# A change to a kernel

A Trainium2 kernel in Tile. Each change is traced through the code before it is run; then its result is given, and at the end why.

## The inputs

From the reference program:

~~~python
D_MODEL = 1024
BATCH = 1
SEQ = 512
DEPTH = 1
N_HEADS = 8
HEAD_DIM = 128
ATTN_WIDTH = N_HEADS * HEAD_DIM
ROPE_THETA = 10000.0
IDX_HEADS = 8
IDX_DIM = 64
IDX_TOPK_MAX = 256
Q_BLOCK = 32
SGU_GROUPS = 8
SGU_WIDTH = 1024
SGU_GROUP_DIM = SGU_WIDTH // SGU_GROUPS
CHUNK = 128
N_GROUPS = 4
EXPERTS_PER_GROUP = 8
N_EXPERTS = N_GROUPS * EXPERTS_PER_GROUP
TOP_K_INNER = 2
D_EXPERT = 256
NORM_EPS = 1e-6
SPLIT_SIZES = (ATTN_WIDTH, ATTN_WIDTH, ATTN_WIDTH,
               IDX_HEADS * IDX_DIM, IDX_DIM, IDX_HEADS,
               SGU_WIDTH, SGU_WIDTH,
               D_MODEL, D_MODEL)
D_IN_PROJ = sum(SPLIT_SIZES)
N_META = 16
BLOCK = 128
LEAD_PAD = BLOCK - N_META
SB_HEAD_DIM = 64
SB_WIDTH = D_MODEL // 2
SB_HEADS = SB_WIDTH // SB_HEAD_DIM
HG_HEAD_DIM = 128
HG_WIDTH = D_MODEL - SB_WIDTH
HG_HEADS = HG_WIDTH // HG_HEAD_DIM
MIX_WIDTH = SB_WIDTH + HG_WIDTH
IN_SPLITS = [SB_WIDTH, SB_WIDTH, SB_WIDTH, HG_WIDTH, HG_WIDTH, HG_WIDTH, HG_WIDTH]
EPS = 1e-6
def setup_inputs(seed=0):
    out = dict(first_inputs(seed))
    for name, value in second_inputs(seed + 1).items():
        if name != "x":
            out[name + "_2"] = value
    return out
def setup_inputs(seed=0):
    import zlib
    import numpy as np
    out = dict(_drawn_inputs(seed))
    spreads = {}
    factors = {'sgu_norm_g': 3.725,
     'b_router_group': 2.747,
     'sb_gain_2': 10.021,
     'hg_gain_2': 17.275,
     'b_router_group_2': 14.6,
     'b_router_expert_2': 24.56,
     'g_final_2': 7.452,
     'b_router_expert': 6.842,
     'g_ffn_2': 5.787}
    for name, (base, spread) in spreads.items():
        noise = np.random.default_rng([zlib.crc32(name.encode()), seed]).standard_normal(out[name].shape)
        drawn = base * np.exp(spread * noise) if base else spread * noise
        out[name] = __import__('jax').numpy.asarray(drawn.astype(out[name].dtype))
    for name, factor in factors.items():
        out[name] = (out[name] * factor).astype(out[name].dtype)
    return out
~~~

## The kernel

This version passes the check below. Parts that the changes do not touch are left out, as marked.

~~~python
import itertools
from contextlib import ExitStack
import numpy as np
import concourse.bass as bass
import concourse.tile as tile
from concourse import mybir
from concourse._compat import with_exitstack
F32 = mybir.dt.float32
F32R = mybir.dt.float32r
BF16 = mybir.dt.bfloat16
I32 = mybir.dt.int32
U32 = mybir.dt.uint32
# ... lines 13 to 17 left out
T = 512
D = 1024
NT = T // 128
KD = D // 128
# ... lines 22 to 39 left out
def after(K, x, y):
    K.tc.add_manual_dep(x.ins, y.ins.name, mybir.DependencyInfo(mybir.DependencyClass.NoSync,
                                                                mybir.DependencyReason.DATA), reason="order")
def position_gap(K, pool, behind=None):
# ... lines 44 to 49 left out
def rsqrt(K, pool, a, n, name, keep=None):
# ... lines 51 to 54 left out
    nc.vector.tensor_scalar(sh, a.bitcast(I32), 1, None, op0=ALU.logical_shift_right)
# ... lines 56 to 82 left out
    def __init__(self, K, pool, nr=4, nb=3):
        self.K, self.pool, self.nr, self.nb = K, pool, nr, nb
# ... lines 85 to 116 left out
    def tile(self, shape, dt, name, tag=None, bufs=None):
        return self.pool.tile(shape, dt, name=name, tag=self.tag, bufs=self.n)
# ... lines 119 to 131 left out
def proj_col(K, W, acc_pool, src, c0, xh, xl, evac, nb=4):
# ... lines 133 to 144 left out
def proj_tok2(K, W, acc_pool, src, c0, xh, xl, evac, extra=None):
# ... lines 146 to 160 left out
def proj_col2(K, W, acc_pool, src, c0, xh, xl, evac, ws=()):
# ... lines 162 to 174 left out
    K.nc.scalar.activation(junk, x, AF.Square, accum_out=out)
def transpose_split(K, work, psp, x_of, r, gainT, hi, lo, name, nps=4, tag="ps"):
    nc = K.nc
    dg = work.tile([128, NT, 128], F32, name=name + "dg")
# ... lines 179 to 181 left out
        ps = psp.tile([128, NT, 128], F32, name=f"{name}p{k}", tag=tag, bufs=nps)
# ... lines 183 to 191 left out
    pss = [psp.tile([128, NT, 128], F32, name=f"{name}p{k}") for k in range(KD)]
# ... lines 193 to 202 left out
    ps = psp.tile([128, NT, 128], F32, name=name + "al")
    for t in range(NT):
        dg = work.tile([128, 512], F32, name=f"{name}dg{t}", tag="rpa", bufs=2)[:, 0:128]
# ... lines 206 to 236 left out
    K.cos = pool.tile([128, NT, 64], F32, name="cos")
    K.sin = pool.tile([128, NT, 64], F32, name="sin")
    K.nsin = pool.tile([128, NT, 64], F32, name="nsin")
    nc.scalar.activation(K.sin, rs, AF.Sin)
    nc.scalar.activation(K.cos, rc, AF.Sin)
def rope(K, work, src, t, heads, half, name, out=None):
# ... lines 243 to 247 left out
    s4 = src.rearrange("p (h two d) -> p h two d", two=2, d=half)
# ... lines 249 to 269 left out
        self.tiles, self.n, self.i = tiles, n, 0
# ... lines 271 to 273 left out
        per = self.n // len(self.tiles)
# ... lines 275 to 277 left out
        self.of, self.i = tile_, 0
    def tile(self, shape, dt, **kw):
        c = self.i % self.of.shape[1]
        self.i += 1
        return self.of[:, c:c + 1].bitcast(dt)
def dense1(K, tc, A, later=None, router=None, dump=None):
# ... lines 284 to 288 left out
    def P(name, stack=st, **kw):
        return stack.enter_context(tc.tile_pool(name=name, bufs=1, reuse_waits="tile", **kw))
    with st:
        cst = P("d1c")
        wp = P("d1w")
        small = st.enter_context(tc.tile_pool(name="d1s", bufs=2, reuse_waits="tile"))
# ... lines 295 to 303 left out
        with tc.tile_pool(name="d1x0", bufs=1, side="right", reuse_waits="tile") as x0:
# ... lines 305 to 312 left out
            with tc.tile_pool(name="d1tp", bufs=1, space=PSUM, reuse_waits="tile") as tp:
# ... lines 314 to 370 left out
                ps = psp.tile([128, 512], F32, name=f"sp{i}_{h}", tag="ps")
# ... lines 372 to 384 left out
                m8 = work.tile([128, 8], F32, name=f"m8_{i}_{q}", tag="m8", bufs=2)
# ... lines 386 to 430 left out
                nm = small.tile([128, 1], F32, name=f"nm{u}", tag="nm", bufs=4)
# ... lines 432 to 494 left out
        with tc.tile_pool(name="d1y", bufs=1, reuse_waits="tile") as yp_:
# ... lines 496 to 507 left out
                ps = psp.tile([128, 4, 128], F32, name=f"mx{gg}", tag="ps")
# ... lines 509 to 558 left out
        rows, junk = block("rows"), block("junk")
        K.table = nc.scalar.preload_act_table_set("natural_log_exp_and_others")
# ... lines 561 to 579 left out
CAP = 64
NE = 32
NPAIR = NE // 2
NOV = 16
OVER_AT = 3
URGENT = 500
FAR = 65536.0
def iota(K, pool, name, n, step, base, chan=0, behind=None):
# ... lines 588 to 595 left out
    K.tri = pool.tile([128, 128], BF16, name="tri")
    nc.vector.tensor_scalar(K.tri, jp, 0.0, None, op0=ALU.is_gt)
    K.ones = pool.tile([128, 128], BF16, name="onesb")
    nc.vector.memset(K.ones, 1.0)
    K.w4 = iota(K, pool, "w4", 4, -1, 8, behind=behind)
    K.i32 = iota(K, pool, "i32", 32, 1, 0, behind=behind)
ROWS = 2 * T
NOWHERE = 2.0 * ROWS
# ... lines 604 to 609 left out
    K.i256 = iota(K, pool, "i256", 256, 1, 0)
    K.e64 = iota(K, pool, "e64", 32, CAP, 0)
    K.sid = iota(K, pool, "sid", 32, 128, 0, 1)
    K.s0 = iota(K, pool, "s0", 32, 128, 0)
    K.back = iota(K, pool, "back", 2 * NT, 128, -int(NOWHERE), 1)
# ... lines 615 to 617 left out
def load_router(K, A, tiles, behind=None):
# ... lines 619 to 625 left out
    for h in range(2):
        rows = slice(h * 512, (h + 1) * 512)
# ... lines 628 to 632 left out
class Chosen:
    def __init__(self, pool):
        self.lg = pool.tile([128, NT, 36], F32, name="lg")
        self.rr = pool.tile([128, NT], F32, name="rr")
        self.gm = pool.tile([128, NT], F32, name="gm")
        self.m8 = pool.tile([128, NT, 8], F32, name="m8")
        self.idx = pool.tile([128, NT, 2], F32, name="idx")
        self.rank = pool.tile([128, NT, 2], F32, name="rank")
        self.slot = pool.tile([128, NT, 2], F32, name="slot")
        self.ohs = pool.tile([128, NT, NE], BF16, name="ohs")
class RouterFront:
    def __init__(self, K, keep, routers, small, work, sfx, bank, rows, junk):
        self.K, self.bank, self.rows, self.junk, self.small, self.sfx = K, bank, rows, junk, small, sfx
        self.gT, self.wr, self.br = routers
        self.keep, self.work = keep, work
        self.at = {}
    def turn(self, t):
        K, nc = self.K, self.K.nc
        hs = K.h[:, t, :]
# ... lines 652 to 675 left out
        self.at[t] = sq, mTs
    def logits(self, t):
        K, nc = self.K, self.K.nc
# ... lines 679 to 683 left out
        nc.scalar.activation(y, y, AF.Exp, scale=-0.5)
# ... lines 685 to 687 left out
        ps = self.bank(f"mlg{t}" + self.sfx)
# ... lines 689 to 693 left out
    def choose(self, t):
        K, nc, keep, V = self.K, self.K.nc, self.keep, self.K.nc.vector
        L, w = keep.lg[:, t, :], self.work(f"mw{t}" + self.sfx)
        gm, m8 = keep.gm[:, t:t + 1], keep.m8[:, t, :]
        gw, bg, gn = w[:, 0:4], w[:, 4:8], w[:, 8:9]
        el, ix, oh = w[:, 16:48], w[:, 48:56].bitcast(U32), [w[:, 56:88], w[:, 88:120]]
        V.tensor_reduce(gm, L[:, 0:4], axis=mybir.AxisListType.X, op=ALU.max)
        V.scalar_tensor_tensor(gw, L[:, 0:4], gm, K.w4, op0=ALU.is_equal, op1=ALU.mult)
        V.tensor_reduce(gn, gw, axis=mybir.AxisListType.X, op=ALU.max)
# ... lines 703 to 709 left out
        V.tensor_scalar(oh[0], K.i32, i0, None, op0=ALU.is_equal)
        V.scalar_tensor_tensor(keep.ohs[:, t, :], K.i32, i1, oh[0], op0=ALU.is_equal, op1=ALU.add)
        V.tensor_scalar(oh[1], K.i32, i1, None, op0=ALU.is_equal)
        self.at[t] = oh, w[:, 120:124]
    def place(self, t):
        K, nc, keep, V = self.K, self.K.nc, self.keep, self.K.nc.vector
        oh, w = self.at.pop(t)
        ps = self.bank(f"mrk{t}" + self.sfx)[:, 0:NE]
        for u in range(t):
            nc.tensor.matmul(ps, K.ones, keep.ohs[:, u, :], start=(u == 0), stop=False)
        K.ranked = nc.tensor.matmul(ps, K.tri, keep.ohs[:, t, :], start=(t == 0), stop=True)
# ... lines 721 to 729 left out
class Ring:
    def __init__(self, K, pools, name):
        self.K, self.pools, self.name, self.i, self.last = K, pools, name, 0, None
# ... lines 733 to 737 left out
    def fill(self, dst, src):
        d = self.K.nc.sync.dma_start(dst, src)
        if self.last is not None:
            after(self.K, d, self.last)
# ... lines 742 to 746 left out
def moe(K, tc, A, sfx, F, first, second, nleft, nring, nlast, order, whole=(), meanwhile=None, out=None):
    nc = K.nc
    st = ExitStack()
    NF = F // 128
    turns = 1 if nlast else 2
    with st:
        P = lambda name, stack=st, **kw: stack.enter_context(tc.tile_pool(name=name + sfx, bufs=1, reuse_waits="tile", **kw))
        rp = P("mring", side="right")
        rp2 = P("mring2", side="right")
        xc = P("mxn")
        lp = P("mringl")
# ... lines 758 to 764 stand in the diff
        py_ = P("mpy", space=PSUM)
        def bank(name, tag):
            return (pg if tag in ("g", "tp") else py_).tile([128, 512], F32, name=name, tag=tag, bufs=2)
        ring = Ring(K, [lp] * nleft + [rp] * (nring - nleft - nlast) + [rp2] * nlast, "rg" + sfx)
        def firsts(p):
            return [(e, nm, hf, A[nm][0, e, hf * 512:(hf + 1) * 512, :].rearrange("(p k) n -> p k n", k=4), [128, 4, 512])
                    for nm in first for hf in range(2) for e in (2 * p, 2 * p + 1)]
        def seconds(p):
# ... lines 773 to 787 stand in the diff
            while nxt[0] < len(jobs) and ring.i < nring + n + (n >= spare):
                if late and nxt[0] == len(jobs) - 2:
                    break
                e, nm, hf, src, shape = jobs[nxt[0]]
                nxt[0] += 1
                wt[e, nm, hf] = ring.load(src, shape)
            if late and nxt[0] == len(jobs) - 2 and ring.i + 1 < nring + n + (n >= spare):
                nxt[0] += 2
                places = [ring.place(j[4]) for j in jobs[-2:]]
                for q in range(2):
                    for (e, nm, hf, src, shape), t in zip(jobs[-2:], places):
                        wt[e, nm, hf] = t
                        c = slice(q * 512, q * 512 + 512)
                        ring.fill(t[:, :, c], src[:, :, c])
# ... lines 802 to 807 stand in the diff
        mi = cst.tile([1, 64], I32, name="mi" + sfx)
        sfr = cst.tile([128, 2, T], U16, name="sfr" + sfx)
        ohs0 = [xn.tile([128, 2, 256], F32R, name="oh0" + sfx)]
        ohs0.append(xt.tile([128, 2, 256], F32R, name="oh1" + sfx, **(dict(tag="xT", bufs=3) if nlast else {})))
        xnh, xnl = {}, {}
        for t in (NT - 1, *range(NT - 1)):
            xnh[t], xnl[t] = ((xc if t > 1 else xn).tile([128, 2, 4, 128], F32R, name=f"xn{i}{t}" + sfx, tag=f"xn{i}{t}",
                                                          bufs=1) for i in "hl")
        def one_hot(ohs, t, s0, s1, n):
            oh = ohs[t // 2][:, t % 2, 0:n]
# ... lines 818 to 834 stand in the diff
                if n == 128:
                    xT = both[:, 4 * h:4 * h + 4, :]
                else:
                    xT = xt.tile([128, 4, n], F32, name=f"xT{h}" + name, tag="xT", bufs=3)
                res.append(xT)
                for k2 in range(2):
                    ps = bank(f"xp{h}{k2}" + name, "tp").rearrange("p (a b) -> p a b", a=2)[:, :, 0:n]
                    for k in range(2):
                        for t in range(NT):
                            nc.tensor.matmul(ps[:, k, :], xnh[t][:, h, 2 * k2 + k, :], oh[t], start=(t == 0),
                                             stop=False)
                            nc.tensor.matmul(ps[:, k, :], xnl[t][:, h, 2 * k2 + k, :], oh[t], start=False,
                                             stop=(t == NT - 1))
                    kk = h * 4 + k2 * 2
                    nc.vector.tensor_tensor(xT[:, k2 * 2:k2 * 2 + 2, :], ps,
                                            gT[:, kk:kk + 2, None].to_broadcast([128, 2, n]), op=ALU.mult)
            return res
        def first_dispatch():
            pss = {(h, k2): bank(f"xp{h}{k2}0" + sfx, ("g", "tp")[h]).rearrange("p (a b) -> p a b", a=2)
                   for h in range(2) for k2 in range(2)}
            for t in range(NT):
                oh = one_hot(ohs0, t, keep.slot[:, t, 0:1], keep.slot[:, t, 1:2], 256)
                for h in range(2):
                    hc = columns(K, t, h)
                    for kk in range(4):
                        ps = pss[h, kk // 2][:, kk % 2, :]
                        first = t == 0 and kk % 2 == 0
# ... lines 862 to 864 left out
                        else:
                            m = nc.tensor.matmul(ps, xnh[t][:, h, kk, :], oh, start=first, stop=False,
                                                 skip_group_check=True)
                            nc.tensor.matmul(ps, xnl[t][:, h, kk, :], oh, start=False, stop=(t == NT - 1),
                                             skip_group_check=True)
                        after(K, m, getattr(K, order[t][h]))
            res = []
            for h in range(2):
                xT = xt.tile([128, 4, 256], F32, name=f"xT{h}0" + sfx, tag="xT", bufs=3)
                res.append(xT)
                for kk in range(2):
                    nc.scalar.activation(xT[:, kk, :], pss[h, 0][:, kk, :], AF.Copy, scale=gT[:, h * 4 + kk:h * 4 + kk + 1])
                nc.vector.tensor_tensor(xT[:, 2:4, :], pss[h, 1],
                                        gT[:, h * 4 + 2:h * 4 + 4, None].to_broadcast([128, 2, 256]), op=ALU.mult)
            return res
        keep = A["front"]
        rr = keep.rr
        for t in (NT - 1, *range(NT - 1)):
            for h in range(2):
                nc.scalar.activation(xnh[t][:, h], columns(K, t, h), AF.Copy)
# ... lines 885 to 985 stand in the diff
            return aT
        def gu(pss):
# ... lines 988 to 1003 stand in the diff
                if q == 0:
                    K.rows_high, K.rows_low = hi, lo
                ys.append((yh, yl))
            return C, ys
        def send(py, gate, rows, name):
            y = wk.tile([128, D], F32, name="ys" + name, tag="y", bufs=2)
            nc.scalar.activation(y[:, 0:512], py[0], AF.Copy, scale=gate)
            nc.vector.tensor_scalar(y[:, 512:D], py[1], gate, None, op0=ALU.mult)
            nc.gpsimd.indirect_dma_start(yd, bass.IndirectOffsetOnAxis(ap=rows, axis=0), y, None,
                                         bounds_check=ROWS - 1, oob_is_err=False)
        def come_back():
            for k in range(2):
# ... lines 1016 to 1034 stand in the diff
            def whole(self, t, tag):
                self.pss[t] = [bank(f"f{t}{q}", tag) for q in range(2)]
                for q in range(2):
                    nc.tensor.matmul(self.pss[t][q], K.ident, K.h[:, t, q * 512:(q + 1) * 512], start=True, stop=False)
            def split(self, t, hi, lo):
                nc.scalar.activation(hi, K.h[:, t, :], AF.Copy)
                nc.vector.tensor_tensor(lo, K.h[:, t, :], f32(hi), op=ALU.subtract)
                self.parts[t] = hi, lo
            def halves(self, t, tag, identr):
                self.pss[t] = [bank(f"f{t}{q}", tag) for q in range(2)]
                for q in range(2):
                    for i, x in enumerate(self.parts[t]):
                        nc.tensor.matmul(self.pss[t][q], identr, x[:, q * 512:(q + 1) * 512], start=(i == 0), stop=False)
            def add(self, t, C, ys, qs=range(2), stop=False):
                for q in qs:
                    for y in ys[q]:
                        nc.tensor.matmul(self.pss[t][q], C[:, t * 128:(t + 1) * 128], y, start=False,
                                         stop=(stop and y is ys[q][1]))
        def finish(sums, identr, C, ys):
# ... lines 1054 to 1072 left out
            def result(t):
# ... lines 1074 to 1076 left out
                act(y, y, AF.Exp, scale=-0.5)
# ... lines 1078 to 1080 left out
                for q in range(2):
                    c = slice(q * 512, (q + 1) * 512)
                    o = os[t // 2][:, t % 2, c]
                    nc.vector.scalar_tensor_tensor(o, sums.pss[t][q], r, gf[:, c], op0=ALU.mult, op1=ALU.mult)
                    nc.sync.dma_start(out[0, t * 128:(t + 1) * 128, c], o)
            for t, q in ((0, 0), (1, 0), (0, 1), (1, 1)):
                square(t, q)
            result(0)
            square(2, 0)
            square(2, 1)
            result(1)
            square(3, 0)
# ... lines 1093 to 1103 stand in the diff
                    with tc.For_i(0, n_over, 1) as j:
                        e = nc.values_load(mi[0:1, bass.ds(j, 1)], engines=[mybir.EngineType.SP], min_val=0,
                                           max_val=NE - 1,
                                           skip_runtime_bounds_check_because="it was held below the number of experts")
                        b3 = ov.tile([128, 3], F32, name="ob3")
                        for i, src in enumerate((K.s0, gsl[:, 0, :], gsl[:, 1, :])):
# ... lines 1110 to 1116 stand in the diff
                            pss.append(ps)
                            for hf in range(2):
                                nc.sync.dma_start(w1, A[nm][0, bass.ds(e, 1), hf * 512:(hf + 1) * 512, :]
                                                  .rearrange("o (p k) n -> p (o k) n", k=4))
# ... lines 1121 to 1127 stand in the diff
                                              .rearrange("o (p k) n -> p (o k) n", k=2))
                            for k in range(2):
                                f = hf * 2 + k
                                for q in range(2):
# ... lines 1132 to 1153 stand in the diff
            todo = [(q, f, s) for q in range(2) for f in range(NF) for s in range(2)]
# ... lines 1155 to 1192 stand in the diff
            sums = Sums()
            sums.whole(0, "c")
            hi, lo = ([ring.place([128, 2, D], F32R) for i in range(2)] for j in range(2))
            identr = wk1.tile([128, 128], F32R, name="identr", tag="sg", bufs=turns)
            nc.scalar.activation(identr, K.ident, AF.Copy)
            for t in (1, 2):
                sums.split(t, hi[t // 2][:, t % 2, :], lo[t // 2][:, t % 2, :])
            fetch(per - 4 * len(first))
            sums.halves(1, "tp", identr)
            C, ys = gated(second_products(late[0], aTs[late[0]]), *places(late[0]))
            t = NT - 1
            for q in range(2):
                ps = bank(f"c{q}{t}l", "g")
                for i, y in enumerate(ys[q]):
                    nc.tensor.matmul(ps, C[:, t * 128:(t + 1) * 128], y, start=(i == 0), stop=(i == 1))
                hs = K.h[:, t, q * 512:(q + 1) * 512]
# ... lines 1209 to 1219 left out
TM = T + NM
def mask_tiles(K, pool):
    K.uneg, K.umeta = (pool.tile([128, 128], F32R, name=n) for n in ("uneg", "umeta"))
    K.oneg = pool.tile([128, 128], F32, name="oneg")
    K.heads = pool.tile([128, 2], F32, name="heads")
    K.lev = [pool.tile([128, 128], mybir.dt.uint8, name=f"lv{i}") for i in range(7)]
# ... lines 1226 to 1239 left out
def dense2_masks(K, temp):
# ... lines 1241 to 1261 left out
    nc.vector.tensor_scalar(real, real, float(NM), None, op0=ALU.is_lt)
# ... lines 1263 to 1266 left out
    nc.vector.scalar_tensor_tensor(um, xf, 32.0, f32(K.uneg), op0=ALU.is_lt, op1=ALU.mult)
# ... lines 1268 to 1275 left out
    for lg in range(7):
        B = float(1 << lg)
# ... lines 1278 to 1280 left out
        nc.vector.scalar_tensor_tensor(K.lev[lg], xf, B, hi, op0=ALU.is_ge, op1=ALU.mult)
# ... lines 1282 to 1292 left out
def dense2(K, tc, A, router, dump=None):
# ... lines 1294 to 1298 left out
    def P(name, stack=st, **kw):
        return stack.enter_context(tc.tile_pool(name=name, bufs=1, reuse_waits="tile", **kw))
    with st:
        cst = P("d2c")
        small = st.enter_context(tc.tile_pool(name="d2s", bufs=2, reuse_waits="tile"))
# ... lines 1304 to 1324 left out
        def bank(name, tag="ps"):
            return (psz if tag == "z" else psp).tile([128, 512], F32, name=name, tag=tag, bufs=BANKS[tag])
        gm, gfm, gain, lbl = (K.vecs[:, 8 * i:8 * i + 8] for i in range(4))
# ... lines 1328 to 1340 left out
        with tc.tile_pool(name="d2x0", bufs=1, side="right", reuse_waits="tile") as x0:
# ... lines 1342 to 1345 left out
            for k in range(KD):
# ... lines 1347 to 1350 left out
                lo = nc.vector.scalar_tensor_tensor(rl_[:, k, :], ps, gfm[:, k:k + 1], f32(rx[:, k, :]), op0=ALU.mult,
# ... lines 1352 to 1375 left out
                dg = x0.tile([128, 128], F32, name=f"n2dg{t}", tag="dg", bufs=2)
# ... lines 1377 to 1426 left out
        first = hp.tile([128, T], F32, name="first")
# ... lines 1428 to 1433 left out
        def levels(h):
            lf = hp.tile([128, TM], F32, name=f"lf{h}", tag="lf", bufs=1)
# ... lines 1436 to 1446 left out
            for lg in range(7):
                B = 1 << lg
                nb = T // (2 * B)
                v4 = lambda ap: ap.rearrange("p (n two b) -> p n two b", two=2, b=B)
                x = hp.tile([128, T], F32, name=f"x{h}{lg}", tag="X", bufs=3)
# ... lines 1452 to 1463 left out
            qe = hp.tile([128, T], F32, name=f"qe{h}", tag="X", bufs=3)
# ... lines 1465 to 1507 left out
            sq = hp.tile([128, T], F32, name=f"hsq{h}", tag="X", bufs=3)
# ... lines 1509 to 1756 left out
def block_pair_kernel(ctx: ExitStack, tc: tile.TileContext, A: dict, out: bass.AP):
    nc = tc.nc
    K = Ctx()
    K.nc, K.tc = nc, tc
    g = ctx.enter_context(tc.tile_pool(name="glob", bufs=1, reuse_waits="tile"))
    gd = ctx.enter_context(tc.tile_pool(name="gdram", bufs=1, space=DRAM))
    K.h = g.tile([128, NT, D], F32, name="hres")
    K.hd = gd.tile([T, D], F32, name="hd")
    K.yd = [gd.tile([ROWS, D], F32, name=f"yd{i}") for i in range(2)]
# ... lines 1766 to 1769 left out
    for i, s in ((1, ""), (2, "_2")):
        B = dict(A)
# ... lines 1772 to 1782 left out
    K.vecs = g.tile([128, 36], F32, name="vecs")
    K.ident = g.tile([128, 128], F32, name="ident")
    K.onef = g.tile([128, 128], F32, name="onef")
# ... lines 1786 to 1793 left out
    mask_tiles(K, masks.enter_context(tc.tile_pool(name="masks", bufs=1, reuse_waits="tile")))
# ... lines 1795 to 1826 left out
~~~

## The check

Each version is built for the chip and then run in the instruction-level simulator with its race detector on. The run must end, and the outputs must be finite and agree with the reference within bounds. A version can fail by a data race, a semaphore race, a deadlock, NaN or inf, wrong values, a read of memory that it has not written, or a refusal by the build. The simulator fills memory that was never written with NaN and refuses most reads of bytes that still belong to an earlier tile. Tile gives a tile its slot at its first write; tiles of one tag take their slots in the order in which the code first writes them, while other ready work may be reordered; a deadlock over slots is found when the kernel is built.

## Change 1, to the kernel above

~~~diff
--- before.py
+++ after.py
@@ -758,7 +758,7 @@
         xt = P("mx")
         cst = P("mc")
         wk1 = P("mw1") if nlast else None
-        P("mgap").tile([128, 152 if nlast else 88], F32, name="gap" + sfx)
+        P("mgap").tile([128, 80 if nlast else 16], F32, name="gap" + sfx)
         xn = P("mn")
         small = st.enter_context(tc.tile_pool(name="ms" + sfx, bufs=2, reuse_waits="tile"))
         pg = P("mpg", space=PSUM)
@@ -773,15 +773,15 @@
             return [(e, second, hf, A[second][0, e, hf * 256:(hf + 1) * 256, :].rearrange("(p k) n -> p k n", k=2),
                      [128, 2, 1024]) for hf in range(NF // 2) for e in (2 * p, 2 * p + 1)]
         late = list(range(NPAIR - 2, NPAIR)) if out is not None else []
-        jobs = []
+        jobs = firsts(0)
         for p in range(NPAIR):
-            jobs += firsts(p) + (seconds(p) if p not in late else [])
+            jobs += (firsts(p + 1) if p + 1 < NPAIR else []) + (seconds(p) if p not in late else [])
         for p in late:
             jobs += seconds(p)
         wt = {}
         used, nxt = [0], [0]
         per = 4 * len(first) + NF
-        spare = nring + OVER_AT * per + 4 * len(first) - 1 if nlast else len(jobs)
+        spare = nring + (OVER_AT + 1) * 4 * len(first) + OVER_AT * NF - 1 if nlast else 2 * len(jobs)
         def fetch(done, less=0):
             used[0] += done
             n = used[0] - less
@@ -802,6 +802,9 @@
         fetch(0)
         gT, wr, br = A["routers"]
         sf = cst.tile([128, 2, NT], F32, name="sf" + sfx)
+        gates = cst.tile([128, 2, NT], F32, name="gates" + sfx)
+        nb = cst.tile([128, NE], F32, name="nb" + sfx)
+        inc = cst.tile([128, NE], F32, name="inc" + sfx)
         gsl = cst.tile([128, 2, 32], F32, name="gsl" + sfx)
         to = cst.tile([128, 32], I32, name="to" + sfx)
         yd = K.yd[int(sfx) - 1]
@@ -818,17 +821,16 @@
             nc.vector.tensor_scalar(oh, K.i256[:, 0:n], s0, None, op0=ALU.is_equal)
             nc.vector.scalar_tensor_tensor(oh, K.i256[:, 0:n], s1, f32(oh), op0=ALU.is_equal, op1=ALU.add)
             return oh
-        def dispatch(base, n, name, behind=None):
+        def places_of(base, n, name, sl=None):
             rel = small.tile([128, 2, NT], F32, name="rel" + name, tag="rel", bufs=2)
-            i = nc.vector.tensor_scalar(rel, sf, base, None, op0=ALU.subtract)
-            if behind is not None:
-                after(K, i, behind)
+            nc.vector.tensor_scalar(rel, of(keep.slot) if sl is None else sl, base, None, op0=ALU.subtract)
             if nlast:
                 both = wk.tile([128, 2, 2, 256], F32R, name="ohs" + name, tag="y", bufs=2)
                 ohs = [both[:, 0], both[:, 1]]
             else:
                 ohs = ohs0
-            oh = [one_hot(ohs, t, rel[:, 0, t:t + 1], rel[:, 1, t:t + 1], n) for t in range(NT)]
+            return [one_hot(ohs, t, rel[:, 0, t:t + 1], rel[:, 1, t:t + 1], n) for t in range(NT)]
+        def dispatch(oh, n, name):
             res = []
             both = xt.tile([128, KD, n], F32, name="xT" + name, tag="xT", bufs=3) if n == 128 else None
             for h in range(2):
@@ -885,101 +887,91 @@
                 nc.gpsimd.tensor_tensor(xnl[t][:, h], columns(K, t, h), f32(xnh[t][:, h]), op=ALU.subtract)
         with tc.high_priority(offset=URGENT):
             xT0 = first_dispatch()
+        def of(ap):
+            return ap.rearrange("p t k -> p k t")
+        def slots(to_gsl, to_rows, sl, c0, pool, tiles=None):
+            if tiles is None:
+                tiles = (pool.tile([128, 8], I32, name=f"si{c0}"), pool.tile([128, 2, 8], I32, name=f"qi{c0}"),
+                         pool.tile([128, 2, 8], F32, name=f"qf{c0}"),
+                         lambda c: pool.tile([128, 128], F32, name=f"oq{c}", tag="oq", bufs=2),
+                         lambda c: pool.tile([128, 3, 16], F32, name=f"op{c}", tag="op", bufs=2))
+            si, qi, qf, oq_of, op_of = tiles
+            nc.vector.tensor_copy(si.rearrange("p (k t) -> p k t", k=2), sl)
+            nc.vector.tensor_scalar(qi[:, 0, :], si, 127, None, op0=ALU.bitwise_and)
+            nc.vector.tensor_scalar(qi[:, 1, :], si, 7, None, op0=ALU.logical_shift_right)
+            nc.vector.tensor_copy(qf, qi)
+            ps = bank(f"mtb{c0}", "y")[:, 0:48]
+            for c in range(8):
+                oq, op = oq_of(c), op_of(c)
+                nc.vector.tensor_scalar(oq, K.i256[:, 0:128], qf[:, 0, c:c + 1], None, op0=ALU.is_equal)
+                t = c % NT
+                for i, v in enumerate((gates[:, c // NT, t:t + 1], rr[:, t:t + 1], K.back[:, c:c + 1])):
+                    nc.vector.tensor_scalar(op[:, i, :], K.i256[:, c0:c0 + 16], qf[:, 1, c:c + 1], v,
+                                            op0=ALU.is_equal, op1=ALU.mult)
+                nc.tensor.matmul(ps, oq, op.rearrange("p a b -> p (a b)"), start=(c == 0), stop=(c == 7))
+            nc.vector.tensor_copy(to_gsl[:, :, c0:c0 + 16], ps[:, 0:32].rearrange("p (a b) -> p a b", a=2))
+            nc.vector.tensor_scalar(to_rows[:, c0:c0 + 16], ps[:, 32:48], NOWHERE, None, op0=ALU.add)
+        def slots_of_rows():
+            y = wk.tile([128, D], F32, name="sfl" + sfx, tag="y", bufs=2)
+            lim, lo = y[:, 0:8], y[:, 8:16].bitcast(I32)
+            lf = y[:, 16:24]
+            lim3, lf3 = (x.rearrange("p (k t) -> p k t", k=2) for x in (lim, lf))
+            nc.vector.tensor_scalar(lim3, of(keep.slot), 4095.0, None, op0=ALU.min)
+            nc.vector.tensor_copy(lo, lim)
+            nc.vector.tensor_scalar(lo, lo, 127, None, op0=ALU.bitwise_and)
+            nc.vector.tensor_copy(lf, lo)
+            nc.vector.tensor_sub(lim, lim, lf)
+            dg = y[:, 512:1024].bitcast(BF16).rearrange("p (i t c) -> p i t c", i=2, t=NT)
+            for k in range(2):
+                ps = bank(f"msr{k}", "y")
+                for i, x in enumerate((lim3, lf3)):
+                    nc.vector.tensor_tensor(dg[:, i], K.ident[:, None, :].to_broadcast([128, NT, 128]),
+                                            x[:, k, :, None].to_broadcast([128, NT, 128]), op=ALU.mult)
+                    nc.tensor.matmul(ps, K.ones, dg[:, i].rearrange("p t c -> p (t c)"), start=(i == 0), stop=(i == 1))
+                nc.scalar.activation(sfr[:, k, :], ps, AF.Copy)
         with tc.tile_pool(name="mr" + sfx, bufs=1, reuse_waits="tile") as rt:
             def tile_(name, shape, dt=F32):
                 return rt.tile(shape, dt, name=name)
             def tt(out, a, b, op):
                 return nc.vector.tensor_tensor(out, a, b, op=op)
-            def of(ap):
-                return ap.rearrange("p t k -> p k t")
             ps = bank("mct", "y")[:, 0:NE]
             for t in range(NT):
                 nc.tensor.matmul(ps, K.ones, keep.ohs[:, t, :], start=(t == 0), stop=(t == NT - 1))
+            d4 = tile_("d4", [128, NT, 4])
+            tt(d4, keep.lg[:, :, 0:4], keep.gm[:, :, None].to_broadcast([128, NT, 4]), ALU.subtract)
+            nc.scalar.activation(d4, d4, AF.Exp)
+            ex = tile_("ex", [128, NT])
+            tt(ex, keep.m8[:, :, 1], keep.m8[:, :, 0], ALU.subtract)
+            nc.scalar.activation(ex, ex, AF.Exp)
+            pg_ = tile_("pgp", [128, NT])
+            nc.vector.tensor_reduce(pg_, d4, axis=mybir.AxisListType.X, op=ALU.add)
+            dn = tile_("dn", [128, NT])
+            nc.vector.scalar_tensor_tensor(dn, ex, 1.0, pg_, op0=ALU.add, op1=ALU.mult)
+            nc.vector.reciprocal(gates[:, 0, :], dn)
+            tt(gates[:, 1, :], gates[:, 0, :], ex, ALU.mult)
+            slots(gsl, to, of(keep.slot), 0, rt)
             cnt = tile_("cnt", [128, NE])
             nc.vector.tensor_copy(cnt, ps)
-            nb = tile_("nb", [128, NE])
             nc.vector.tensor_scalar(nb, cnt, float(CAP), None, op0=ALU.is_gt)
             for j in range(1, 4):
                 nc.vector.scalar_tensor_tensor(nb, cnt, float(CAP + 128 * j), nb, op0=ALU.is_gt, op1=ALU.add)
-            inc = tile_("inc", [128, NE])
             zer = tile_("zer", [128, NE])
             nc.vector.memset(zer, 0.0)
             nc.vector.tensor_tensor_scan(inc, nb, zer, 0.0, op0=ALU.add, op1=ALU.add)
-            dl = tile_("dl", [128, NE])
-            tt(dl, inc, nb, ALU.subtract)
-            nc.vector.tensor_scalar(dl, dl, 128.0, float(NE * CAP - CAP), op0=ALU.mult, op1=ALU.add)
-            tt(dl, dl, K.e64, ALU.subtract)
-            oh = tile_("oh", [128, 2, NT, NE])
-            tt(oh, K.i32[:, None, None, :].to_broadcast([128, 2, NT, NE]),
-               of(keep.idx)[:, :, :, None].to_broadcast([128, 2, NT, NE]), ALU.is_equal)
-            tt(oh, oh, dl[:, None, None, :].to_broadcast([128, 2, NT, NE]), ALU.mult)
-            nc.vector.tensor_reduce(sf, oh, axis=mybir.AxisListType.X, op=ALU.add)
-            far = tile_("far", [128, 2, NT])
-            nc.vector.tensor_scalar(far, of(keep.rank), float(CAP), None, op0=ALU.is_ge)
-            tt(sf, sf, far, ALU.mult)
-            nc.vector.scalar_tensor_tensor(far, of(keep.idx), float(CAP), of(keep.rank), op0=ALU.mult, op1=ALU.add)
-            tt(sf, sf, far, ALU.add)
-            le = tile_("le", [1, NOV, NE])
-            nc.vector.tensor_tensor(le, inc[0:1, None, :].to_broadcast([1, NOV, NE]),
-                                    K.i256[0:1, 0:NOV, None].to_broadcast([1, NOV, NE]), op=ALU.is_le)
-            mf = tile_("mf", [1, 64])
-            nc.vector.memset(mf, 0.0)
-            nc.vector.tensor_reduce(mf[:, 0:NOV], le, axis=mybir.AxisListType.X, op=ALU.add)
-            nc.vector.tensor_scalar(mf[:, 0:NOV], mf[:, 0:NOV], float(NE - 1), None, op0=ALU.min)
-            nc.vector.tensor_copy(mf[:, 32:33], inc[0:1, NE - 1:NE])
-            nc.vector.tensor_copy(mi, mf)
-            d4 = tile_("d4", [128, NT, 4])
-            tt(d4, keep.lg[:, :, 0:4], keep.gm[:, :, None].to_broadcast([128, NT, 4]), ALU.subtract)
-            nc.scalar.activation(d4, d4, AF.Exp)
-            pg_ = tile_("pgp", [128, NT])
-            nc.vector.tensor_reduce(pg_, d4, axis=mybir.AxisListType.X, op=ALU.add)
-            nc.vector.reciprocal(pg_, pg_)
-            ex = tile_("ex", [128, NT])
-            tt(ex, keep.m8[:, :, 1], keep.m8[:, :, 0], ALU.subtract)
-            nc.scalar.activation(ex, ex, AF.Exp)
-            dn = tile_("dn", [128, NT])
-            nc.vector.tensor_scalar(dn, ex, 1.0, None, op0=ALU.add)
-            nc.vector.reciprocal(dn, dn)
-            gates = tile_("gates", [128, 2, NT])
-            tt(gates[:, 0, :], dn, pg_, ALU.mult)
-            tt(gates[:, 1, :], gates[:, 0, :], ex, ALU.mult)
-            si = tile_("si", [128, 8], I32)
-            nc.vector.tensor_copy(si, sf.rearrange("p k t -> p (k t)"))
-            qi = tile_("qi", [128, 2, 8], I32)
-            nc.vector.tensor_scalar(qi[:, 0, :], si, 127, None, op0=ALU.bitwise_and)
-            nc.vector.tensor_scalar(qi[:, 1, :], si, 7, None, op0=ALU.logical_shift_right)
-            qf = tile_("qf", [128, 2, 8])
-            nc.vector.tensor_copy(qf, qi)
-            ps = bank("mtb", "y")
-            for c in range(8):
-                oq = rt.tile([128, 128], F32, name=f"oq{c}", tag="oq", bufs=2)
-                nc.vector.tensor_scalar(oq, K.i256[:, 0:128], qf[:, 0, c:c + 1], None, op0=ALU.is_equal)
-                op = rt.tile([128, 3, 32], F32, name=f"op{c}", tag="op", bufs=2)
-                t = c % NT
-                for i, v in enumerate((gates[:, c // NT, t:t + 1], rr[:, t:t + 1], K.back[:, c:c + 1])):
-                    nc.vector.tensor_scalar(op[:, i, :], K.i256[:, 0:32], qf[:, 1, c:c + 1], v,
-                                            op0=ALU.is_equal, op1=ALU.mult)
-                nc.tensor.matmul(ps[:, 0:96], oq, op.rearrange("p a b -> p (a b)"), start=(c == 0), stop=(c == 7))
-            nc.vector.tensor_copy(gsl, ps[:, 0:64].rearrange("p (a b) -> p a b", a=2))
-            nc.vector.tensor_scalar(to, ps[:, 64:96], NOWHERE, None, op0=ALU.add)
-            for k in range(2):
-                ps = bank(f"msr{k}", "c")
-                for t in range(NT):
-                    dg = rt.tile([128, 128], F32, name=f"dg{k}{t}", tag="oq", bufs=2)
-                    nc.vector.tensor_scalar(dg, K.ident, sf[:, k, t:t + 1], None, op0=ALU.mult)
-                    nc.tensor.matmul(ps[:, t * 128:(t + 1) * 128], K.onef, dg, start=True, stop=True)
-                nc.scalar.activation(sfr[:, k, :], ps, AF.Copy)
+            nc.vector.tensor_copy(mi[:, 32:33], inc[0:1, NE - 1:NE])
         wk = P("mw")
         wk1 = wk1 or wk
         steps = meanwhile(wk) if meanwhile else iter(())
-        def glu(ps_g, ps_u, scale, name, pool=None):
+        def glu(ps_g, ps_u, scale, name):
             sg = wk1.tile([128, F], F32, name="sg" + name, tag="sg", bufs=turns)
             nc.scalar.activation(sg, ps_g, AF.Silu, scale=scale)
-            K.gated = nc.vector.scalar_tensor_tensor(sg, ps_u, scale, sg, op0=ALU.mult, op1=ALU.mult)
+            nc.vector.scalar_tensor_tensor(sg, ps_u, scale, sg, op0=ALU.mult, op1=ALU.mult)
+            return sg
+        def turned(sg, name, pool=None):
             ps = bank("ap" + name, "tp")
             s4 = sg.rearrange("s (h p k) -> s h k p", h=NF // 2, k=2)
             for f in range(NF):
-                K.glued = nc.tensor.transpose(ps[:, f * 128:(f + 1) * 128], s4[:, f // 2, f % 2, :], K.ident)
+                in_turn(nc.tensor.transpose(ps[:, f * 128:(f + 1) * 128], s4[:, f // 2, f % 2, :], K.ident))
             aT = (pool or wk1).tile([128, NF, 128], F32, name="aT" + name, **(dict(tag="xT", bufs=3) if pool else
                                                                              dict(tag="aT", bufs=turns)))
             K.glu_end = nc.scalar.activation(aT, ps[:, 0:F].rearrange("p (f t) -> p f t", f=NF), AF.Copy)
@@ -988,16 +980,19 @@
             if F == 256:
                 return pss[0][:, 0:F], pss[0][:, F:2 * F]
             return pss[0], pss[1]
-        def gated(py, sid, gate, name, pool=None):
-            C = (pool or wk1).tile([128, T], F32R, name="C" + name, **(dict(tag="xT", bufs=3) if pool else
-                                                                       dict(tag="C", bufs=turns)))
-            i = nc.vector.tensor_scalar(C, sfr[:, 0, :], sid, None, op0=ALU.is_equal)
-            if name == str(OVER_AT + 1):
-                after(K, i, K.gated)
+        behind = [None]
+        def in_turn(m):
+            if behind[0] is not None:
+                after(K, m, behind[0])
+            behind[0] = m
+        def gated(py, sid, gate, name, c_pool=None, y_pool=None):
+            x = dict(tag="xT", bufs=3)
+            C = (c_pool or wk1).tile([128, T], F32R, name="C" + name, **(x if c_pool else dict(tag="C", bufs=turns)))
+            nc.vector.tensor_scalar(C, sfr[:, 0, :], sid, None, op0=ALU.is_equal)
             nc.vector.scalar_tensor_tensor(C, sfr[:, 1, :], sid, f32(C), op0=ALU.is_equal, op1=ALU.add)
             ys = []
             for q in range(2):
-                y = wk.tile([128, 2, 512], F32R, name=f"y{q}" + name, tag="y", bufs=2)
+                y = (y_pool or wk).tile([128, 2, 512], F32R, name=f"y{q}" + name, **(x if y_pool else dict(tag="y", bufs=2)))
                 yh, yl = y[:, 0, :], y[:, 1, :]
                 hi = nc.scalar.activation(yh, py[q], AF.Copy, scale=gate)
                 lo = nc.vector.scalar_tensor_tensor(yl, py[q], gate, f32(yh), op0=ALU.mult, op1=ALU.subtract)
@@ -1016,19 +1011,16 @@
                 for t in range(NT):
                     r = k * T + t * 128
                     nc.gpsimd.dma_start(K.h[:, t, :], yd[r:r + 128, :], accum_op=ALU.add)
-        def combine(py, sid, gate, name):
-            C, ys = gated(py, sid, gate, name)
-            for q in range(2):
-                for t in range(NT):
-                    ps = bank(f"c{q}{t}" + name, "c")
-                    for i, y in enumerate(ys[q]):
-                        m = nc.tensor.matmul(ps, C[:, t * 128:(t + 1) * 128], y, start=(i == 0), stop=(i == 1))
-                        if q and out is None and name == str(NPAIR - 2):
-                            held[0].append(m)
+        def combine(rows, q, part, pss):
+            for t in range(NT):
+                if not part:
+                    pss.append(bank(f"c{q}{t}", "cg"[t // 2]))
+                C, ys = rows[part]
+                for i, y in enumerate(ys[q]):
+                    nc.tensor.matmul(pss[t], C[:, t * 128:(t + 1) * 128], y, start=(part + i == 0), stop=(part + i == 2))
+                if part:
                     hs = K.h[:, t, q * 512:(q + 1) * 512]
-                    a = nc.vector.tensor_add(hs, ps, hs)
-                    if q and out is None and name == str(NPAIR - 2):
-                        held[1].append(a)
+                    nc.vector.tensor_add(hs, pss[t], hs)
         class Sums:
             def __init__(self):
                 self.pss, self.parts = {}, {}
@@ -1093,11 +1085,41 @@
             result(2)
             square(3, 1)
             result(3)
+        def overflow():
+            sc = wk.tile([128, D], F32, name="ovs" + sfx, tag="y", bufs=2)
+            oh = sc[:, 0:256].rearrange("p (k t e) -> p k t e", k=2, t=NT)
+            dl, le, mf = sc[:, 256:288], sc[0:1, 288:800].rearrange("p (j e) -> p j e", j=NOV), sc[0:1, 800:832]
+            far = sc[:, 832:840].rearrange("p (k t) -> p k t", k=2)
+            si, qi = sc[:, 840:848].bitcast(I32), sc[:, 848:864].bitcast(I32).rearrange("p (i c) -> p i c", i=2)
+            qf = sc[:, 864:880].rearrange("p (i c) -> p i c", i=2)
+            def tt(out, a, b, op):
+                return nc.vector.tensor_tensor(out, a, b, op=op)
+            tt(dl, inc, nb, ALU.subtract)
+            nc.vector.tensor_scalar(dl, dl, 128.0, float(NE * CAP - CAP), op0=ALU.mult, op1=ALU.add)
+            tt(dl, dl, K.e64, ALU.subtract)
+            tt(oh, K.i32[:, None, None, :].to_broadcast([128, 2, NT, NE]),
+               of(keep.idx)[:, :, :, None].to_broadcast([128, 2, NT, NE]), ALU.is_equal)
+            tt(oh, oh, dl[:, None, None, :].to_broadcast([128, 2, NT, NE]), ALU.mult)
+            nc.vector.tensor_reduce(sf, oh, axis=mybir.AxisListType.X, op=ALU.add)
+            nc.vector.tensor_scalar(far, of(keep.rank), float(CAP), None, op0=ALU.is_ge)
+            tt(sf, sf, far, ALU.mult)
+            nc.vector.scalar_tensor_tensor(far, of(keep.idx), float(CAP), of(keep.rank), op0=ALU.mult, op1=ALU.add)
+            tt(sf, sf, far, ALU.add)
+            tt(le, inc[0:1, None, :].to_broadcast([1, NOV, NE]), K.i256[0:1, 0:NOV, None].to_broadcast([1, NOV, NE]),
+               ALU.is_le)
+            nc.vector.tensor_reduce(mf[:, 0:NOV], le, axis=mybir.AxisListType.X, op=ALU.add)
+            nc.vector.tensor_scalar(mf[:, 0:NOV], mf[:, 0:NOV], float(NE - 1), None, op0=ALU.min)
+            nc.vector.tensor_copy(mi[:, 0:NOV], mf[:, 0:NOV])
+            sc2 = wk.tile([128, D], F32, name="ovt" + sfx, tag="y", bufs=2)
+            slots(gsl, to, sf, 16, None,
+                  (si, qi, qf, lambda c: sc2[:, 128 * (c % 4):128 * (c % 4) + 128],
+                   lambda c: sc2[:, 512 + 48 * (c % 4):560 + 48 * (c % 4)].rearrange("p (i c) -> p i c", i=3)))
         def beyond():
             n_over = nc.values_load(mi[0:1, 32:33], min_val=0, max_val=NOV,
                                     skip_runtime_bounds_check_because="1024 assignments make at most 15 blocks")
             w = ring.place([128, 2048]) if nlast else None
             with tc.If(n_over > 0):
+                overflow()
                 with tc.tile_pool(name="mo" + sfx, bufs=1, reuse_waits="tile") as ov:
                     w = w or ov.tile([128, 2048], F32, name="ow")
                     w1, w2 = (w.rearrange("p (a b) -> p a b", a=a) for a in (4, 2))
@@ -1110,7 +1132,7 @@
                             nc.vector.tensor_copy(b3[:, i:i + 1], src[:, bass.ds(j + NPAIR, 1)])
                         bi = ov.tile([128, 1], I32, name="obi")
                         nc.vector.tensor_copy(bi, to[:, bass.ds(j + NPAIR, 1)])
-                        xT = dispatch(b3[:, 0:1], 128, "o")
+                        xT = dispatch(places_of(b3[:, 0:1], 128, "o", sf), 128, "o")
                         pss = []
                         for i, nm in enumerate(first):
                             ps = bank(f"og{i}", "g" if len(first) > 1 else "c")
@@ -1121,7 +1143,9 @@
                                 for k in range(4):
                                     kk = hf * 4 + k
                                     nc.tensor.matmul(ps, xT[hf][:, k, :], w1[:, k, :], start=(kk == 0), stop=(kk == KD - 1))
-                        aT = glu(*gu(pss), b3[:, 2:3], "o")
+                        behind[0] = None
+                        aT = turned(glu(*gu(pss), b3[:, 2:3], "o"), "o")
+                        behind[0] = None
                         py = [bank(f"oy{q}", "y") for q in range(2)]
                         for hf in range(NF // 2):
                             nc.sync.dma_start(w2, A[second][0, bass.ds(e, 1), hf * 256:(hf + 1) * 256, :]
@@ -1132,22 +1156,18 @@
                                     nc.tensor.matmul(py[q], aT[:, f, :], w2[:, k, q * 512:(q + 1) * 512], start=(f == 0),
                                                      stop=(f == NF - 1))
                         send(py, b3[:, 1:2], bi, "o")
-        def first_products(p, xT):
-            fetch(4 * len(first), p == OVER_AT and nlast > 0)
+        def first_products(p, xT, middle):
             c0 = 128 * (p % 2)
-            pss = []
+            pss = [bank(f"gg{i}_{p}", "c" if len(first) > 1 and p % 2 else "g") for i in range(len(first))]
             for i, nm in enumerate(first):
-                ps = bank(f"gg{i}_{p}", "c" if len(first) > 1 and p % 2 else "g")
-                pss.append(ps)
                 for kk in range(KD):
+                    if i * KD + kk == len(first) * KD // 2:
+                        middle()
                     for s in range(2):
-                        m = nc.tensor.matmul(ps[64 * s:64 * s + 64, :], xT[kk // 4][:, kk % 4, c0 + 64 * s:c0 + 64 * s + 64],
-                                         wt[2 * p + s, nm, kk // 4][:, kk % 4, :], start=(kk == 0), stop=(kk == KD - 1))
-                        if p == OVER_AT + 1:
-                            after(K, m, K.glued)
-            if out is None and p == NPAIR - 1:
-                for c in held[0]:
-                    after(K, c, m)
+                        in_turn(nc.tensor.matmul(pss[i][64 * s:64 * s + 64, :],
+                                                 xT[kk // 4][:, kk % 4, c0 + 64 * s:c0 + 64 * s + 64],
+                                                 wt[2 * p + s, nm, kk // 4][:, kk % 4, :], start=(kk == 0),
+                                                 stop=(kk == KD - 1)))
             return pss
         def second_products(p, aT):
             py = [bank(f"py{q}_{p}", "y") for q in range(2)]
@@ -1155,38 +1175,53 @@
             if out is not None and p == NPAIR - 1:
                 todo.sort(key=lambda j: j[1] >= NF - 2)
             for q, f, s in todo:
-                nc.tensor.matmul(py[q][64 * s:64 * s + 64, :], aT[:, f, 64 * s:64 * s + 64],
-                                 wt[2 * p + s, second, f // 2][:, f % 2, q * 512:(q + 1) * 512],
-                                 start=(f == 0), stop=(f == NF - 1))
+                m = nc.tensor.matmul(py[q][64 * s:64 * s + 64, :], aT[:, f, 64 * s:64 * s + 64],
+                                     wt[2 * p + s, second, f // 2][:, f % 2, q * 512:(q + 1) * 512],
+                                     start=(f == 0), stop=(f == NF - 1))
+                if p not in late:
+                    in_turn(m)
             return py
         def places(p):
             return K.sid[:, p:p + 1], gsl[:, 0, p:p + 1], str(p)
-        held = [], []
-        xT, aTs = xT0, {}
+        xT, sg, aTs = xT0, {}, {}
         for p in range(NPAIR):
-            pss = first_products(p, xT)
+            fetch(4 * len(first))
             if p % 2 and p + 1 < NPAIR:
-                xT = dispatch(128.0 * (p + 1), 256, str(p + 1), K.gated if p > OVER_AT else None)
+                oh = places_of(128.0 * (p + 1), 256, str(p + 1))
+            def middle():
+                if p:
+                    aTs[p - 1] = turned(sg.pop(p - 1), str(p - 1))
+            pss = first_products(p, xT, middle)
+            if p != OVER_AT:
+                sg[p] = glu(*gu(pss), gsl[:, 1, p:p + 1], str(p))
+            if p and p - 1 not in late:
+                fetch(NF, p == OVER_AT and nlast > 0)
+                py = second_products(p - 1, aTs[p - 1])
+                if p < NPAIR - 1:
+                    send(py, gsl[:, 0, p - 1:p], to[:, p - 1:p], str(p - 1))
+                    if p == NPAIR - 2:
+                        come_back()
+            if p % 2 and p + 1 < NPAIR:
+                xT = dispatch(oh, 256, str(p + 1))
             if p == OVER_AT:
                 beyond()
-            if p not in late:
-                fetch(per - 4 * len(first))
-            aTs[p] = glu(*gu(pss), gsl[:, 1, p:p + 1], str(p), xt if p in late[1:] else None)
-            if p in late:
-                continue
-            if p == NPAIR - 1:
-                for a in held[1]:
-                    after(K, a, K.gated)
-            py = second_products(p, aTs[p])
-            if p < NPAIR - 2:
-                send(py, gsl[:, 0, p:p + 1], to[:, p:p + 1], str(p))
-                if p == NPAIR - 3:
-                    come_back()
-            else:
-                combine(py, *places(p))
+                sg[p] = glu(*gu(pss), gsl[:, 1, p:p + 1], str(p))
+            if p == NPAIR // 2:
+                slots_of_rows()
             if p > OVER_AT:
                 for _ in range(3):
                     next(steps, None)
+        aT = turned(sg.pop(NPAIR - 1), str(NPAIR - 1), xt if late else None)
+        aTs[NPAIR - 1] = aT
+        if not late:
+            pss = [[], []]
+            rows = [gated(py, *places(NPAIR - 2), None, xt)]
+            combine(rows, 0, 0, pss[0])
+            fetch(NF)
+            rows.append(gated(second_products(NPAIR - 1, aT), *places(NPAIR - 1)))
+            combine(rows, 0, 1, pss[0])
+            for part in range(2):
+                combine(rows, 1, part, pss[1])
         for _ in steps:
             pass
         if late:
~~~

### Trace

1. The diff, hunk by hunk.
   - The gap tile shrinks by 72 floats.
   - Job order becomes firsts(0), then firsts(p+1) and seconds(p). `spare` is recounted.
   - `gates`, `nb` and `inc` move to `cst`.
   - `dispatch` splits into `places_of` (tag "y" or `ohs0`) and `dispatch` (tags "xT", "tp").
   - `slots` and `slots_of_rows` are new (bank "y"). The routing block shrinks to columns 0..15.
   - `glu` splits into `glu` and `turned`.
   - `in_turn` chains TensorE instructions. `gated` gains pools.
   - `combine` accumulates two pairs in banks "c" and "g".
   - `overflow()` runs inside the `If`.
   - The main loop is skewed by one pair.

2. Space. `gates` is 2*4 floats = 32 B, and `nb` and `inc` are 128 B each, 288 B in all. The gap loses 72*4 = 288 B. The sum cancels exactly. The scoped "mr" pool loses the `oh` and `le` temporaries and half of `op`.

3. Does the ring deliver jobs in read order? The loop reads firsts(0); then firsts(1), seconds(0); then firsts(2), seconds(1). The list is firsts(0), firsts(1), seconds(0), firsts(2), seconds(1). With `late`, the tail is firsts(14), seconds(13), firsts(15), seconds(14), seconds(15), and the reads follow that. Each `fetch` counts what its own step reads. Without `late`, p=15 counts NF for pair 14 and the tail's `fetch(NF)` counts pair 15, so the total equals the job count.

4. Does the place taken in `beyond` break the count? Let f = len(first). At p=3, four fetches of 4f and three of NF have been made, so used = 16f+3NF. With `less`=1 loading stops at nring+used-1, and `w` takes that position. Its slot last held job used-1, the last weight of seconds(2), which is read before `beyond()`. All positions before `w` are consumed when n = nring+16f+3NF-1, which is `spare` exactly: `nring + (OVER_AT + 1) * 4 * len(first) + OVER_AT * NF - 1`. This closes.

5. Does `slots` at c0=0 agree with the old table? `si` is `(k t)`, so column c has k=c//4 and t=c%4, matching `gates[:, c // NT, t:t + 1]` and `K.back[:, c:c + 1]`. `op` is 3*16 = 48 columns: PSUM 0..31 go to `gsl`, 32..47 to `to`. Ordinary slots are below 2048, so `>>7` gives 0..15. The value of `keep.slot` for a rank at or above CAP is in left-out lines; `first_dispatch` already takes it unmasked, and `FAR`=65536 shifts to 512, outside the table. "mct" and "mtb0" take the two "y" banks, so the late copy of `cnt` still finds its bank.

6. Are the gates the same numbers? `dn = (ex+1)*sum`, gate 0 is its reciprocal, gate 1 is that times `ex`. Algebraically this is the old product.

7. `slots_of_rows`, bf16 exactness. The slot is capped at 4095. The low part is 0..127 and the rest at most 31*128 = 3968, both exact in bf16. The capped value 4095 meets no sid of pair 14 or 15 (below 2048). `dg` needs 2*4*128 = 1024 bf16 in `y[:, 512:1024]`, which is 512 floats: it fits. The two matmuls write 512 fp32 columns, one bank, start on i=0 and stop on i=1. `sfr` is U16 in SBUF, so the narrow-write rule for PSUM does not apply. It is written at p=8 and first read by `gated` after the loop; `beyond` uses `send`, not `sfr`.

8. Are `sf`, `gsl` and `to` columns 16..31 ever read unwritten? All readers sit in the `If` body after `overflow()`, which writes them with c0=16. `mi[:, 32:33]` is written before the load of `n_over`; `mi[:, 0:NOV]` is written in `overflow` before the loop. In `sc`: `oh` 0..255, `dl` 256..287, `le` 288..799, `mf` 800..831, `far` 832..839, `si` 840..847, `qi` 848..863, `qf` 864..879, all disjoint. `sc2` uses at most 512+48*3+48 = 704 floats. `oq` and `op` share one tile, so reuse every fourth c is a dependency Tile orders against the matmul.

9. Tag "y", two slots, at p=3 with `nlast`: `oh`, the send of pair 2, `sc`, `sc2`, the loop's `ohs`, the loop's send. `oh` is last read by `dispatch` before `sc`; `sc` is last read in `slots` before the loop. Every predecessor two back is finished by earlier code, so there is no cycle.

10. Tags "sg" and "aT" with `turns`=1. sg(2) is consumed in `middle` of p=3 and aT(2) by `second_products(2)`. Then "o" takes both, and sg(3) comes after `beyond`. That is why glu is deferred at OVER_AT. Pair 14's aT stays in `wk1`, while pair 15's goes to `xt` under `late`. `identr` takes "sg" after sg(15) is turned.

11. Tag "xT", three slots: A and B hold pairs 2,3; dispatch at p=3 takes the third and A, both after first_products(3). The overflow tile takes B. No tile waits on its own reader.

12. Can the `in_turn` edges contradict data? The chain is half of first_products(p), transposes(p-1), other half, second_products(p-1): program order. sg(p-1) needs only products of p-1. `behind[0] = None` stands before and after the overflow transposes, so no edge leaves the loop body. Transposes between accumulating matmuls use bank "tp"; the Trainium skill's PSUM page limits the clearing by a first matmul to its own bank and quadrants, so the sum in "g" or "c" survives.

13. PSUM at p=3: with two `first` tensors, products sit in both "c" banks and "og" takes "g"; with one, they sit in "g" and "og" takes "c". "mtb16" takes "y" after `send` frees it.

14. The tail without `late`. py(14) is held in both "y" banks until `gated`, then py(15) follows. Rows of 14 use two "xT" slots of 4 KiB, rows of 15 the two "y" slots. Sums for t=0,1 lie in "c", for t=2,3 in "g". Start is true only for part+i=0 and stop only for part+i=2, four matmuls per sum. q=1 takes the banks after the q=0 additions. Two `C` tiles live together need `turns`=2, thus `nlast`=0. The call lines are left out; the aT of the late pair living in `xt` fits `nlast` going with `out`.

15. Sends: pairs 0..13, the last at p=14, then `come_back`. Pairs 14 and 15 are combined. Nothing is counted twice. The additions to `K.h` and the accumulating DMAs share a tile that Tile tracks.

16. Weighing. No step ends in a failure. The riskiest new access is the pair of live `C` tiles, closed by `bufs=turns` being 2 when `nlast` is 0. Next is the ring place in `beyond`, closed by the new `spare`. The forecast is that the check is met, with remaining doubt over the unprinted call arguments.

Verdict before the run: it passes the check (chance of passing: 80 in 100).

### Result

The version passed the check. It also gave the right result on a Trainium2 chip.

## Why change 1 passed

A near version deadlocked:

~~~text
DeadlockException: Deadlock detected!
Tile sgo_12041 (needed by I-11847, BassTileConditionalBlock from kernel.py::1121) is waiting for a slot of tag 'sg' of pool 'mw12' (bufs=1); all of that tag's slots are held by sg3_11732.
Tile rg259_12070 (needed by I-12071, InstDMACopy from kernel.py::739) is waiting for a slot of tag 'ring14' of pool 'mring22' (bufs=1); all of that tag's slots are held by rg244_11634.
If the tiles on a line above must be live at the same time, raise bufs= for their tag or give some of them another tag.
  line 1856, in kernel: with tile.TileContext(nc) as tc:
~~~

From that version to this one:

~~~diff
--- before.py
+++ after.py
@@ -1193,5 +1193,6 @@
                     aTs[p - 1] = turned(sg.pop(p - 1), str(p - 1))
             pss = first_products(p, xT, middle)
-            sg[p] = glu(*gu(pss), gsl[:, 1, p:p + 1], str(p))
+            if p != OVER_AT:
+                sg[p] = glu(*gu(pss), gsl[:, 1, p:p + 1], str(p))
             if p and p - 1 not in late:
                 fetch(NF, p == OVER_AT and nlast > 0)
@@ -1205,4 +1206,5 @@
             if p == OVER_AT:
                 beyond()
+                sg[p] = glu(*gu(pss), gsl[:, 1, p:p + 1], str(p))
             if p == NPAIR // 2:
                 slots_of_rows()
~~~

The tightest place is pair 3 (`OVER_AT`), where `beyond()` runs inside the skewed loop. When `nlast` is nonzero, `turns` is 1, so tag "sg" has one slot.

In this version `middle` turns `sg` of pair 2 and frees the slot. `if p != OVER_AT:` then skips the gate of pair 3. The conditional block's `glu(..., "o")` takes the slot and `turned` releases it. Only after `beyond()` does `sg[p] = glu(...)` write `sg3`. Until then the products of pair 3 wait in PSUM. With two `first` tensors they are in "c" while `og` uses "g"; with one they are in "g" while `og` uses "c".

The near version wrote `sg3` before `beyond()`. Its last reader is `turned` in `middle` of pair 4, behind the block. The message shows this: `sgo_12041`, needed by the conditional block, waits for tag 'sg' (bufs=1), held by `sg3_11732`. The message's second line, `rg259_12070` waiting on the slot of `rg244_11634`, is likely a consequence, since later weights cannot be consumed while the block waits.

The rule comes from the message and the code: with a one-slot tag, a tile that a conditional block writes cannot get the slot while the last reader of the tile that holds it has to wait behind that block. The build found the cycle, so the near version gave no program.

The trace in hindsight. The forecast was right. Step 10 decided it: with `turns`=1, sg(2) is consumed in `middle` of p=3, "o" takes the slot, and sg(3) comes after `beyond`. Step 13 closed the cost of that deferral, the products held in PSUM. Step 16 named the two live `C` tiles and the ring place as riskiest, while the near run shows the "sg" slot was the tight one. Step 14 rested on unprinted call arguments for `nlast`, and step 5 on left-out lines for ranks at or above `CAP`. The simulator pass settles the doubts about slots, ring and space in the build. The separate chip run gave the right result; whether either input takes the overflow branch is not printed.

To carry over. When a loop is skewed so that a tile's reader moves to the next trip, check every use of that tag between writer and reader, conditional blocks included, against `bufs`. Where the writer is deferred instead, check that the PSUM banks it reads are left alone meanwhile.
